# A change to a kernel

A Trainium2 kernel in Tile. Each change is traced through the code before it is run; then its result is given, and at the end why.

## The inputs

From the reference program:

~~~python
D_MODEL = 2048
BATCH = 1
SEQ = 256
DEPTH = 1
N_ATT_HEADS = 8
HEAD_DIM = 128
ATT_WIDTH = N_ATT_HEADS * HEAD_DIM
MOBA_BLOCK = 256
MOBA_TOPK = 3
Q_CHUNK = 128
N_SGU_GROUPS = 8
SGU_GROUP_DIM = 128
SGU_WIDTH = N_SGU_GROUPS * SGU_GROUP_DIM
SGU_CHUNK = 128
IN_SPLITS = (ATT_WIDTH, ATT_WIDTH, ATT_WIDTH, ATT_WIDTH,
             SGU_WIDTH, SGU_WIDTH, SGU_WIDTH,
             D_MODEL, D_MODEL)
IN_WIDTH = 4 * ATT_WIDTH + 3 * SGU_WIDTH + 2 * D_MODEL
EPS = 1e-6
NEG_INF = -1e30
kernel_name = "hybrid_moba_gmlp_gated_layer"
_drawn_inputs = setup_inputs
def setup_inputs(seed: int = 0) -> dict:
    key = jax.random.key(seed)
    ks = jax.random.split(key, 12)
    f32 = jnp.float32
    x = jax.random.normal(ks[0], (BATCH, SEQ, D_MODEL), f32)
    norm_g = 1.0 + 0.02 * jax.random.normal(ks[1], (DEPTH, D_MODEL), f32)
    w_in = jax.random.normal(ks[2], (DEPTH, D_MODEL, IN_WIDTH), f32) * D_MODEL ** -0.5
    q_norm_g = 1.0 + 0.02 * jax.random.normal(ks[3], (DEPTH, HEAD_DIM), f32)
    k_norm_g = 1.0 + 0.02 * jax.random.normal(ks[4], (DEPTH, HEAD_DIM), f32)
    sgu_norm_g = 1.0 + 0.02 * jax.random.normal(ks[5], (DEPTH, SGU_GROUP_DIM), f32)
    w_spatial = jax.random.normal(ks[6], (DEPTH, N_SGU_GROUPS, SGU_CHUNK, SGU_CHUNK), f32) * SGU_CHUNK ** -0.5
    b_spatial = 1.0 + 0.1 * jax.random.normal(ks[7], (DEPTH, N_SGU_GROUPS, SGU_CHUNK), f32)
    w_proj_a = jax.random.normal(ks[8], (DEPTH, ATT_WIDTH, D_MODEL), f32) * ATT_WIDTH ** -0.5
    w_proj_b = jax.random.normal(ks[9], (DEPTH, SGU_WIDTH, D_MODEL), f32) * SGU_WIDTH ** -0.5
    w_out = jax.random.normal(ks[10], (DEPTH, D_MODEL, D_MODEL), f32) * D_MODEL ** -0.5
    return {"x": x, "norm_g": norm_g, "w_in": w_in, "q_norm_g": q_norm_g,
            "k_norm_g": k_norm_g, "sgu_norm_g": sgu_norm_g, "w_spatial": w_spatial,
            "b_spatial": b_spatial, "w_proj_a": w_proj_a, "w_proj_b": w_proj_b,
            "w_out": w_out}
def setup_inputs(seed=0):
    import zlib
    import numpy as np
    out = dict(_drawn_inputs(seed))
    spreads = {}
    factors = {'norm_g': 6.342, 'q_norm_g': 8.0, 'k_norm_g': 8.0, 'sgu_norm_g': 8.0, 'b_spatial': 2.845}
    for name, (base, spread) in spreads.items():
        noise = np.random.default_rng([zlib.crc32(name.encode()), seed]).standard_normal(out[name].shape)
        drawn = base * np.exp(spread * noise) if base else spread * noise
        out[name] = __import__('jax').numpy.asarray(drawn.astype(out[name].dtype))
    for name, factor in factors.items():
        out[name] = (out[name] * factor).astype(out[name].dtype)
    return out
~~~

## The kernel

This version passes the check below.

~~~python
from contextlib import ExitStack
import numpy as np
import concourse.bacc as bacc
import concourse.bass as bass
import concourse.tile as tile
from concourse import mybir
from concourse.bass_utils import run_bass_kernel_spmd
from concourse.masks import make_identity
from concourse._compat import with_exitstack
F32 = mybir.dt.float32
F32R = mybir.dt.float32r
BF16 = mybir.dt.bfloat16
U8 = mybir.dt.uint8
AF = mybir.ActivationFunctionType
ALU = mybir.AluOpType
AX = mybir.AxisListType
P = 128
S = 256
D = 2048
KT = D // P
H = 8
EPS = 1e-6
NEG_INF = -1e30
ATT_SCALE = P ** -0.5
WORDS = 2048
B = 512
COLS = {"q": 0, "k": 1024, "v": 2048, "za": 3072, "ub": 4096, "vb": 5120, "zb": 6144,
        "ga": 7168, "gb": 9216}
SK = (0, 1, 2, 3)
MIXED = (4, 5, 0, 1, 6, 2, 3, 7)
GATE = (5, 0, 1, 6, 2, 3, 4, 7)
OUT = ((0, 1, 4, 2, 5, 3, 6, 7), (4, 0, 1, 5, 2, 3, 6, 7))
PLAIN = (0, 1, 2, 3, 4, 5, 6, 7)
NVEC = KT + 2 + H
def schedule():
    s = []
    def quad(name, c, order):
        s.extend(("quad", name, c, kp, n) for n, kp in enumerate(order))
    quad("q", 0, PLAIN)
    for name in ("k", "v", "za", "vb", "ub", "zb"):
        quad(name, 0, MIXED)
    for c in range(4):
        quad("g", c, GATE)
        s.extend(("proj", "proj", c, q, q) for q in range(4))
    for c in range(2):
        quad("out", c, OUT[c])
    return s
@with_exitstack
def hybrid_layer_kernel(
    ctx: ExitStack,
    tc: tile.TileContext,
    w: bass.AP,
    xT: bass.AP,
    x: bass.AP,
    wsT: bass.AP,
    sg: bass.AP,
    out: bass.AP,
):
    nc = tc.nc
    G = schedule()
    NG = len(G)
    const = ctx.enter_context(tc.tile_pool(name="const", bufs=1))
    big = ctx.enter_context(tc.tile_pool(name="big", bufs=10))
    unit = ctx.enter_context(tc.tile_pool(name="unit", bufs=10))
    wpool = ctx.enter_context(tc.tile_pool(name="wpool", bufs=6))
    small = ctx.enter_context(tc.tile_pool(name="small", bufs=4))
    psum = ctx.enter_context(tc.tile_pool(name="psum", bufs=1, space=bass.MemoryType.PSUM))
    def slot(dtype, name):
        return big.tile([P, WORDS], dtype, tag="big", name=name)
    def u(name, dtype=F32):
        return unit.tile([P, B], dtype, tag="u", name=name)
    def bank(b, name):
        return psum.tile([P, B], F32, tag=f"b{b}", name=name)
    def f(ap):
        return ap.bitcast(F32)
    raw, wh, wl, th, tl = {}, {}, {}, {}, {}
    def strassen(i):
        if i >= NG or G[i][0] != "quad" or G[i][1] == G[0][1]:
            return False
        return G[i][3] in SK or (G[i][1] == "g" and G[i][3] == 4)
    def load_piece(i, a, b):
        nc.sync.dma_start(raw[i][:, a:b], w[i, :, a:b])
    def new_raw(i):
        raw[i] = wpool.tile([P, WORDS], F32, tag="raw", bufs=5, name=f"raw{i}")
    def load(i, pieces=1):
        if i >= NG:
            return
        new_raw(i)
        n = WORDS // pieces
        for a in range(pieces):
            load_piece(i, a * n, (a + 1) * n)
    def halve(h, l, r):
        nc.scalar.copy(h, r)
        nc.vector.tensor_tensor(l, r, f(h), op=ALU.subtract)
    def split(i, pieces=1, js=None):
        if i >= NG:
            return
        r = raw[i]
        if not strassen(i):
            if i not in wh:
                wh[i] = wpool.tile([P, WORDS], F32R, tag="wh", bufs=3, name=f"wh{i}")
                wl[i] = wpool.tile([P, WORDS], F32R, tag="wl", bufs=3, name=f"wl{i}")
            n = WORDS // pieces
            for j in js or range(pieces):
                sl = slice(j * n, (j + 1) * n)
                halve(wh[i][:, sl], wl[i][:, sl], r[:, sl])
            return
        t = wpool.tile([P, WORDS], F32, tag="raw", bufs=5, name=f"t{i}")
        two = t[:, 0:2 * B].rearrange("p (a n) -> p a n", a=2)
        nc.vector.tensor_tensor(two, r[:, B:3 * B].rearrange("p (a n) -> p a n", a=2),
                                r[:, None, 0:B].to_broadcast([P, 2, B]), op=ALU.add)
        nc.vector.tensor_tensor(t[:, 2 * B:3 * B], t[:, 0:B], r[:, 2 * B:3 * B], op=ALU.add)
        nc.vector.tensor_tensor(t[:, 3 * B:], t[:, 2 * B:3 * B], r[:, 3 * B:], op=ALU.add)
        wh[i] = wpool.tile([P, 3 * B], F32R, tag="whp", bufs=3, name=f"whp{i}")
        wl[i] = wpool.tile([P, 3 * B], F32R, tag="wlp", bufs=2, name=f"wlp{i}")
        th[i] = wpool.tile([P, WORDS], F32R, tag="wh", bufs=3, name=f"th{i}")
        tl[i] = wpool.tile([P, WORDS], F32R, tag="wl", bufs=3, name=f"tl{i}")
        a, b = slice(0, 2 * B), slice(2 * B, WORDS)
        nc.scalar.copy(wh[i], r[:, B:])
        for sl in (a, b):
            nc.scalar.copy(th[i][:, sl], t[:, sl])
        nc.vector.tensor_tensor(wl[i], r[:, B:], f(wh[i]), op=ALU.subtract)
        for sl in (a, b):
            nc.vector.tensor_tensor(tl[i][:, sl], t[:, sl], f(th[i][:, sl]), op=ALU.subtract)
    X = {}
    def heads(ap):
        return ap.rearrange("p (h d) -> p h d", d=P)
    xv = const.tile([P, NVEC + S], F32, name="xv")
    vec = xv[:, 0:NVEC]
    xt = [slot(F32, f"xt{i}").rearrange("p (k t) -> p k t", t=S) for i in range(2)]
    xh, xl = [], []
    def load_x(p0, p1):
        nc.sync.dma_start(xt[p0 // 8][:, p0 % 8:(p1 - 1) % 8 + 1, :],
                          xT[:, NVEC + p0 * S:NVEC + p1 * S].rearrange("p (k t) -> p k t", t=S))
    new_raw(0)
    nc.sync.dma_start(xv, xT[:, 0:NVEC + S])
    load_piece(0, 0, B)
    load_piece(0, B, 2 * B)
    load_x(1, 2)
    load_piece(0, 2 * B, WORDS)
    load_x(2, 4)
    load(1, pieces=2)
    load_x(4, 8)
    load(2, pieces=2)
    load_x(8, 10)
    load(3, pieces=2)
    load_x(10, 12)
    load_x(12, 16)
    xn = [slot(F32, f"xnat{m}") for m in range(2)]
    def load_nat():
        for m in range(2):
            nc.sync.dma_start(xn[m], x[m * P:(m + 1) * P, :])
    for i in range(2):
        xh.append(slot(F32R, f"xuh{i}").rearrange("p (k t) -> p k t", t=S))
        xl.append(slot(F32R, f"xul{i}").rearrange("p (k t) -> p k t", t=S))
    warm = unit.tile([P, B], BF16, tag="u", name="warm")
    nc.vector.memset(warm, 0.0)
    ps_w = bank(0, "ps_w")
    for _ in range(8):
        nc.tensor.matmul(ps_w, warm[:, 0:P], warm, start=True, stop=True)
    def split_x(kp, js=None):
        i, a = kp // 4, 2 * (kp % 4)
        for j in js or range(2):
            src = xv[:, NVEC:] if kp + j == 0 else xt[i][:, a + j, :]
            nc.scalar.activation(xt[i][:, a + j, :], src, AF.Copy, scale=vec[:, 2 * kp + j:2 * kp + j + 1])
        sl = slice(a + js[0], a + js[0] + 1) if js else slice(a, a + 2)
        src = xt[i][:, sl, :]
        nc.scalar.copy(xh[i][:, sl, :], src)
        nc.vector.tensor_tensor(xl[i][:, sl, :], src, f(xh[i][:, sl, :]), op=ALU.subtract)
    ident = const.tile([P, P], F32, name="ident")
    make_identity(nc, ident)
    mhalf = const.tile([P, 8], F32, name="mhalf")
    nc.gpsimd.memset(mhalf, -0.5)
    ninf = const.tile([P, 1], F32, name="ninf")
    nc.gpsimd.memset(ninf, NEG_INF)
    tri_f = u("tri_f").rearrange("p (h t) -> p h t", t=P)
    nc.gpsimd.memset(tri_f, 1.0)
    nc.gpsimd.affine_select(out=tri_f, in_=tri_f, pattern=[[0, 4], [1, P]], base=0,
                            channel_multiplier=-1, compare_op=ALU.is_gt, fill=0.0)
    tri = const.tile([P, 4, P], U8, name="tri")
    nc.gpsimd.tensor_copy(tri, tri_f)
    gain = const.tile([P, P], F32, name="gain")
    def load_mix():
        X["ws"] = [u(f"ws{c}") for c in range(2)]
        for c in range(2):
            t = heads(X["ws"][c])
            nc.sync.dma_start(t, wsT[:, 4 * c:4 * c + 4, :])
            nc.gpsimd.affine_select(out=t, in_=t, pattern=[[0, 4], [1, P]], base=0,
                                    channel_multiplier=-1, compare_op=ALU.is_ge, fill=0.0)
        nc.sync.dma_start(gain, bass.AP(tensor=sg.tensor, offset=sg.offset, ap=[[0, P], [1, P]]))
    rstd = const.tile([P, 2], F32, name="rstd")
    ssum = const.tile([P, 2], F32, name="ssum")
    def rsqrt(dst, src, n, count):
        ms = small.tile([P, 8], F32, tag="ms", name="ms")
        nc.vector.tensor_scalar(ms[:, :n], src, 1.0 / count, EPS, op0=ALU.mult, op1=ALU.add)
        nc.gpsimd.tensor_tensor(dst, ms[:, :n], mhalf[:, :n], op=ALU.pow)
    def stats():
        for m in range(2):
            nc.scalar.activation(xn[m], xn[m], AF.Square, accum_out=ssum[:, m:m + 1])
        rsqrt(rstd, ssum, 2, D)
    def spare(t):
        return t.rearrange("p (k h) t -> p k h t", h=2)[:, :, 0, P:]
    def forms_4():
        Fs = u("F4").rearrange("p (a k t) -> p a k t", a=4, t=P)
        four_forms(Fs, xt[1][:, 0:2, :])
        X["F4"] = Fs[:, :, 0]
    def halves_4():
        nc.scalar.copy(spare(xh[0]), X["F4"])
        nc.vector.tensor_tensor(spare(xl[0]), X["F4"], f(spare(xh[0])), op=ALU.subtract)
    def forms(src, name):
        Fs = slot(F32, f"F{name}").rearrange("p (a k t) -> p a k t", a=4, t=P)
        four_forms(Fs, src)
        X["F", name] = Fs
    def four_forms(Fs, src):
        X4 = src.rearrange("p (k h) t -> p k h t", h=2)
        a11, a12, a21, a22 = X4[:, :, 0, 0:P], X4[:, :, 1, 0:P], X4[:, :, 0, P:], X4[:, :, 1, P:]
        F = [Fs[:, a] for a in range(4)]
        nc.vector.tensor_tensor(F[0], a22, a21, op=ALU.subtract)
        nc.vector.scalar_tensor_tensor(F[1], F[0], -1.0, a11, op0=ALU.mult, op1=ALU.subtract)
        nc.vector.tensor_tensor(F[2], a11, a21, op=ALU.subtract)
        nc.vector.tensor_tensor(F[3], a12, F[1], op=ALU.add)
    def halves_f(name):
        Fh = X["Fh", name] = slot(F32R, f"Fh{name}").rearrange("p (a k t) -> p a k t", a=4, t=P)
        Fl = X["Fl", name] = slot(F32R, f"Fl{name}").rearrange("p (a k t) -> p a k t", a=4, t=P)
        nc.scalar.copy(Fh, X["F", name])
        nc.vector.tensor_tensor(Fl, X["F", name], f(Fh), op=ALU.subtract)
    def three(acc, hi, lo, bh, bl, start, stop, first=False):
        order = ((lo, bh), (hi, bh), (hi, bl))
        if first:
            order = ((hi, bh), (lo, bh), (hi, bl))
        for n, (a, b) in enumerate(order):
            nc.tensor.matmul(acc, a, b, start=(start and n == 0), stop=(stop and n == 2))
    BLK = {"12": 0, "11": 1, "22": 2, "21": 3}
    def direct(L, hs, ls, i, kp, start, stop):
        t, a = kp // 4, 2 * (kp % 4)
        order = [(c, kh) for c in range(4) for kh in range(2)]
        if i == 0:
            order = [(c, kh) for kh in range(2) for col in (1, 0) for c in (col, 2 + col)]
        for c, kh in order:
            r, col = c // 2, c % 2
            hi = hs[t][:, a + kh, r * P:(r + 1) * P]
            lo = ls[t][:, a + kh, r * P:(r + 1) * P]
            o = BLK[f"{kh + 1}{col + 1}"] * B
            three(L[c], hi, lo, wh[i][:, o:o + B], wl[i][:, o:o + B], start[c == 3] and kh == 0, stop and kh == 1,
                  first=(i == 0))
    def seven(E, L, i, kp, first, last, started, hs, ls, Fh, Fl):
        a = 2 * (kp % 4)
        def A(kh, r):
            return hs[kp // 4][:, a + kh, r * P:(r + 1) * P], ls[kp // 4][:, a + kh, r * P:(r + 1) * P]
        def Fm(n):
            if kp == 4:
                return spare(hs[0])[:, n], spare(ls[0])[:, n]
            return Fh[:, n, kp, :], Fl[:, n, kp, :]
        def W(b):
            o = (BLK[b] - 1) * B
            return wh[i][:, o:o + B], wl[i][:, o:o + B]
        def T(n):
            return th[i][:, n * B:(n + 1) * B], tl[i][:, n * B:(n + 1) * B]
        for acc, (hi, lo), (bh, bl) in ((L[0], A(1, 0), W("21")), (L[1], Fm(3), W("22")), (E[0], A(0, 0), W("11")),
                                       (E[3], Fm(0), T(0)), (E[2], Fm(2), T(1)), (E[1], Fm(1), T(2)),
                                       (L[2], A(1, 1), T(3))):
            three(acc, hi, lo, bh, bl, first if any(acc is e for e in E) else not started, last and any(acc is e for e in E))
    def early(E, name, res=None):
        c11, h, c22, c12 = (u(f"{name}_{n}") for n in ("c11", "h", "c22", "c12"))
        nc.scalar.copy(c11, E[0])
        nc.vector.tensor_tensor(h, E[1], c11, op=ALU.add)
        nc.vector.tensor_tensor(c12, E[3], h, op=ALU.add)
        nc.vector.tensor_tensor(h, E[2], h, op=ALU.add)
        nc.vector.tensor_tensor(c22, E[3], h, op=ALU.add)
        if res:
            for t, r, op in ((c11, res[0], ALU.add), (c12, res[1], ALU.subtract), (h, res[2], ALU.add),
                             (c22, res[3], ALU.subtract)):
                nc.vector.tensor_tensor(t, t, r, op=op)
        return c11, c12, h, c22
    def final_one(L, e, j, sl=slice(0, B)):
        nc.vector.tensor_tensor(e[j][:, sl], L[j][:, sl], e[j][:, sl], op=ALU.subtract if j % 2 else ALU.add)
    def final(L, e):
        for j in range(4):
            final_one(L, e, j)
        c11, c12, h, c22 = e
        return [[c11, c12], [h, c22]]
    def sums(C, name):
        for m in range(2):
            for c in range(2):
                ss = small.tile([P, 4], F32, tag="ss", bufs=8, name="ss")
                junk = u("junk")
                scale = rstd[:, m:m + 1] if name == "k" else 1.0
                for h in range(4):
                    nc.scalar.activation(junk[:, h * P:(h + 1) * P], C[m][c][:, h * P:(h + 1) * P], AF.Square,
                                         scale=scale, accum_out=ss[:, h:h + 1])
                rs = small.tile([P, 4], F32, tag="rs", bufs=8, name="rs")
                rsqrt(rs, ss, 4, P)
                if name == "k":
                    nc.vector.tensor_scalar(rs, rs, scale, None, op0=ALU.mult)
                X["rs", name, m, c] = rs
    def norm_qk(name):
        C = X[name]
        for m in range(2):
            for c in range(2):
                for h in range(4):
                    sl = C[m][c][:, h * P:(h + 1) * P]
                    nc.scalar.activation(sl, sl, AF.Copy, scale=X["rs", name, m, c][:, h:h + 1])
    def norm_v():
        C = X["vb"]
        for m in range(2):
            for c in range(2):
                for h in range(4):
                    sl = C[m][c][:, h * P:(h + 1) * P]
                    nc.scalar.activation(sl, sl, AF.Copy, scale=X["rs", "vb", m, c][:, h:h + 1])
                t = heads(C[m][c])
                nc.vector.tensor_tensor(t, t, gain[:, None, :].to_broadcast([P, 4, P]), op=ALU.mult)
    def func(name, fn):
        for m in range(2):
            for c in range(2):
                nc.scalar.activation(X[name][m][c], X[name][m][c], fn, scale=rstd[:, m:m + 1])
    def transpose4(b, src, name):
        ps = bank(b, name)
        for h in range(4):
            nc.tensor.transpose(ps[:, h * P:(h + 1) * P], src[:, h * P:(h + 1) * P], ident)
        return ps.rearrange("p (h t) -> p h t", t=P)
    def turn_qk(name, banks):
        dst = X[name + "T"] = slot(F32, name + "T").rearrange("p (h t) -> p h t", t=S)
        col = KT + (0 if name == "q" else 1)
        for n, (m, c) in enumerate(((0, 0), (1, 0), (0, 1), (1, 1))):
            ps = transpose4(banks[n], X[name][m][c], f"ps_{name}T{m}{c}")
            nc.scalar.activation(dst[:, 4 * c:4 * c + 4, m * P:(m + 1) * P], ps, AF.Copy, scale=vec[:, col:col + 1])
    def score(banks):
        X["S1"] = slot(F32, "S1").rearrange("p (h t) -> p h t", t=S)
        for hg in range(2):
            X["S0", hg] = u(f"S0{hg}").rearrange("p (h t) -> p h t", t=P)
        qT, kT = X["qT"], X["kT"]
        n = 0
        for hg in range(2):
            for c, b in ((0, 0), (1, 0), (1, 1)):
                ps = bank(banks[n % 4], f"ps_s{c}{hg}{b}")
                n += 1
                for h in range(4):
                    nc.tensor.matmul(ps[:, h * P:(h + 1) * P], qT[:, 4 * hg + h, c * P:(c + 1) * P],
                                     kT[:, 4 * hg + h, b * P:(b + 1) * P], start=True, stop=True)
                pv = ps.rearrange("p (h t) -> p h t", t=P)
                dst = X["S0", hg] if c == 0 else X["S1"][:, 4 * hg:4 * hg + 4, b * P:(b + 1) * P]
                nc.scalar.copy(dst, pv)
                if b == c:
                    nc.vector.copy_predicated(dst, tri, ninf[:, None, :].to_broadcast([P, 4, P]))
    def softmax(hg):
        for c in range(2):
            s = X["S0", hg] if c == 0 else X["S1"][:, 4 * hg:4 * hg + 4, :]
            mx = small.tile([P, 4], F32, tag="mx", name="mx")
            nc.vector.reduce_max(mx, s, axis=AX.X)
            nm = small.tile([P, 4], F32, tag="nm", name="nm")
            nc.vector.tensor_scalar_mul(nm, mx, -ATT_SCALE)
            sm = small.tile([P, 4], F32, tag="sm", name="sm")
            for h in range(4):
                nc.scalar.activation(s[:, h, :], s[:, h, :], AF.Exp, bias=nm[:, h:h + 1], scale=ATT_SCALE,
                                     accum_out=sm[:, h:h + 1])
            rc = X["rc", c, hg] = small.tile([P, 4], F32, tag="rc", bufs=4, name="rc")
            nc.vector.reciprocal(rc, sm)
    def turn_p(hg, banks):
        pt = X["PT", hg] = slot(F32, f"PT{hg}")[:, 0:12 * P].rearrange("p (n h t) -> p n h t", n=3, t=P)
        for n, (c, b) in enumerate(((0, 0), (1, 0), (1, 1))):
            s = X["S0", hg] if c == 0 else X["S1"][:, 4 * hg:4 * hg + 4, :]
            ps = bank(banks[n], f"ps_p{hg}{n}")
            for h in range(4):
                nc.tensor.transpose(ps[:, h * P:(h + 1) * P], s[:, h, b * P:(b + 1) * P], ident)
            nc.scalar.activation(pt[:, n], ps.rearrange("p (h t) -> p h t", t=P), AF.Copy, scale=rstd[:, b:b + 1])
    def attend(hg, banks):
        v, pt = X["v"], X["PT", hg]
        for c in range(2):
            ps = bank(banks[c], f"ps_a{hg}{c}")
            for h in range(4):
                sl = slice(h * P, (h + 1) * P)
                nc.tensor.matmul(ps[:, sl], pt[:, c, h, :], v[0][hg][:, sl], start=True, stop=(c == 0))
                if c == 1:
                    nc.tensor.matmul(ps[:, sl], pt[:, 2, h, :], v[1][hg][:, sl], start=False, stop=True)
            za = X["za"][c][hg]
            for h in range(4):
                sl = slice(h * P, (h + 1) * P)
                nc.scalar.activation(za[:, sl], za[:, sl], AF.Copy, scale=X["rc", c, hg][:, h:h + 1])
            with tc.high_priority():
                nc.vector.tensor_tensor(za, ps, za, op=ALU.mult)
    def mix(banks):
        for c in range(2):
            for m in range(2):
                vn = X["vb"][m][c]
                ps = bank(banks[2 * c + m], f"ps_m{c}{m}")
                for j in range(4):
                    sl = slice(j * P, (j + 1) * P)
                    nc.tensor.matmul(ps[:, sl], X["ws"][c][:, sl], vn[:, sl], start=True, stop=True)
                for j in range(4):
                    sl = slice(j * P, (j + 1) * P)
                    g = KT + 2 + 4 * c + j
                    nc.scalar.activation(vn[:, sl], ps[:, sl], AF.Identity, bias=vec[:, g:g + 1])
    def spatial():
        for m in range(2):
            for c in range(2):
                nc.vector.tensor_tensor(X["ub"][m][c], X["ub"][m][c], X["vb"][m][c], op=ALU.mult)
    def gate_b():
        for m in range(2):
            for c in range(2):
                nc.vector.tensor_tensor(X["zb"][m][c], X["zb"][m][c], X["ub"][m][c], op=ALU.mult)
    def halves(dst_h, dst_l, ps):
        nc.scalar.copy(dst_h, ps)
        nc.vector.tensor_tensor(dst_l, ps, f(dst_h), op=ALU.subtract)
    def turn_z(name, banks):
        X[name + "h"] = slot(F32R, name + "h").rearrange("p (k t) -> p k t", t=S)
        X[name + "l"] = slot(F32R, name + "l").rearrange("p (k t) -> p k t", t=S)
        for n, (m, c) in enumerate(((0, 0), (1, 0), (0, 1), (1, 1))):
            ps = transpose4(banks[n % len(banks)], X[name][m][c], f"ps_{name}{m}{c}")
            d = (slice(None), slice(4 * c, 4 * c + 4), slice(m * P, (m + 1) * P))
            halves(X[name + "h"][d], X[name + "l"][d], ps)
    def turn_m(c, banks):
        i = c % 2
        for a in ("mh", "ml") + (("mf",) if i == 0 else ()):
            if (a, i) not in X:
                X[a, i] = slot(F32 if a == "mf" else F32R, f"{a}{i}").rearrange("p (k t) -> p k t", t=S)
        for m in range(2):
            ps = transpose4(banks[m % len(banks)], X["m", c][m], f"ps_mT{c}{m}")
            d = (slice(None), slice(c // 2, 8, 2), slice(m * P, (m + 1) * P))
            if i == 0:
                nc.scalar.copy(X["mf", i][d], ps)
            if i == 0 and c == 0 and m == 1:
                continue
            halves(X["mh", i][d], X["ml", i][d], ps)
    def merge(c, Y):
        g = X["g", c]
        for m in range(2):
            nc.vector.tensor_tensor(g[m][0], Y[m], g[m][0], op=ALU.mult)
        for m in range(2):
            nc.vector.tensor_tensor(g[m][1], Y[2 + m], g[m][1], op=ALU.mult)
            nc.vector.tensor_tensor(g[m][0], g[m][0], g[m][1], op=ALU.add)
        X["m", c] = [g[0][0], g[1][0]]
    def mm_rows(acc, hl, i, kts, k0, first, last, by_row=False):
        order = [(kk, m) for kk in range(4) for m in range(2)]
        if by_row:
            order = [(kk, m) for m in range(2) for kk in range(4)]
        for kk, m in order:
            hi, lo = hl(k0 + kk, m)
            three(acc[m], hi, lo, wh[i][:, kk * B:(kk + 1) * B], wl[i][:, kk * B:(kk + 1) * B],
                  first and kk == 0, last and kk == 3)
    xres = {}
    def load_res(c):
        xres[c] = [u(f"xres{c}{j}") for j in range(4)]
        for j, t in enumerate(xres[c]):
            m, o = j // 2, (2 * c + j % 2) * B
            nc.scalar.dma_start(t, x[m * P:(m + 1) * P, o:o + B])
    def post_out(c, L, e):
        for j in range(4):
            m, o = j // 2, (2 * c + j % 2) * B
            pieces = 2 if (c, j) == (1, 3) else 1
            n = B // pieces
            for a in range(pieces):
                sl = slice(a * n, (a + 1) * n)
                final_one(L, e, j, sl)
                nc.sync.dma_start(out[m * P:(m + 1) * P, o + a * n:o + (a + 1) * n], e[j][:, sl])
    first = {}
    for i, g in enumerate(G):
        first.setdefault((g[1], g[2]), i)
    later = {}
    def at(i, fn, *a):
        later.setdefault(i, []).append((fn, a))
    free = {}
    def aux(fn, *a, n0=0, n1=4):
        fn(*a, free["banks"][n0:n1])
    i0 = first["q", 0]
    at(i0 + 3, load_nat)
    at(i0 + 4, forms_4)
    at(i0 + 5, lambda: forms(xt[0], "x"))
    at(i0 + 5, stats)
    at(i0 + 6, halves_f, "x")
    at(i0 + 20, halves_4)
    i0 = first["k", 0]
    at(i0 + 1, sums, None, "q")
    at(i0 + 3, norm_qk, "q")
    i0 = first["v", 0]
    at(i0 + 0, turn_qk, "q", None)
    at(i0 + 1, sums, None, "k")
    at(i0 + 3, norm_qk, "k")
    i0 = first["za", 0]
    at(i0 + 0, turn_qk, "k", None)
    at(i0 + 1, score, None)
    at(i0 + 2, softmax, 0)
    at(i0 + 2, softmax, 1)
    i0 = first["vb", 0]
    at(i0 + 0, turn_p, 0, None)
    at(i0 + 0, turn_p, 1, None)
    at(i0 + 0, func, "za", AF.Silu)
    at(i0 + 1, attend, 0, None)
    at(i0 + 1, attend, 1, None)
    at(i0 + 3, load_mix)
    i0 = first["ub", 0]
    at(i0 + 0, turn_z, "za", None)
    at(i0 + 1, func, "vb", AF.Gelu_apprx_tanh)
    at(i0 + 2, sums, None, "vb")
    at(i0 + 4, norm_v)
    i0 = first["zb", 0]
    at(i0 + 0, mix, None)
    at(i0 + 1, func, "ub", AF.Gelu_apprx_tanh)
    at(i0 + 2, spatial)
    i0 = first["g", 0]
    at(i0 + 1, func, "zb", AF.Silu)
    at(i0 + 6, gate_b)
    at(first["proj", 0] + 0, turn_z, "zb", "late")
    at(first["proj", 3] + 1, turn_m, 0, "L01")
    at(first["proj", 3] + 1, turn_m, 2, "L23")
    at(first["proj", 3] + 2, lambda: forms(X["mf", 0], "m"))
    at(first["proj", 3] + 2, halves_f, "m")
    at(first["proj", 3] + 2, turn_m, 1, "L01")
    at(first["out", 0] + 0, turn_m, 3, "L3")
    at(first["out", 0] + 0, load_res, 0)
    at(first["out", 1] - 1, load_res, 1)
    ordered = ExitStack()
    ordered.enter_context(tc.manual_schedule(engines={mybir.EngineType.Activation, mybir.EngineType.DVE}))
    split_x(0, [0])
    split(0, 4, [0])
    split(0, 4, [1])
    split_x(0, [1])
    split(0, 4, [2])
    split(0, 4, [3])
    for kp in range(1, 4):
        split_x(kp)
        if kp < 2:
            split(kp, 4)
    def fac(name):
        if name == "out":
            return [X.get(("mh", i)) for i in range(2)], [X.get(("ml", i)) for i in range(2)]
        return xh, xl
    def direct22(i):
        return any(not strassen(j) for j in range(i - G[i][4], i))
    E, L = [0, 2, 4, 3], [1, 5, 6, 7]
    e = None
    for i, (kind, name, c, kp, n) in enumerate(G):
        if i == 8:
            ordered.close()
        if i:
            load(i + 3)
        split(i + 2, 2 if i < 2 else 1)
        if i < 4:
            split_x(i + 4)
        plain = i < 8
        if kind == "quad":
            if n == 0:
                if i and G[i - 1][0] == "quad":
                    E, L = L, E
                Lt = [bank(b, f"acc_{name}{c}_{j}") for j, b in enumerate(L[:3])]
                Et = None
            if len(Lt) == 3 and (plain or not strassen(i)):
                Lt.append(bank(L[3], f"acc_{name}{c}_3"))
            if strassen(i) and Et is None:
                Et = [bank(b, f"seven_{name}{c}_{j}") for j, b in enumerate(E)]
            if strassen(i):
                last = 4 if name == "g" else SK[-1]
                f8 = "m" if name == "out" else "x"
                seven(Et, Lt, i, kp, kp == SK[0], kp == last, n > 0, *fac(name), X["Fh", f8], X["Fl", f8])
                if kp == last:
                    e = early(Et, f"{name}{c}", xres.get(c) if name == "out" else None)
            else:
                direct(Lt, *fac(name), i, kp, (n == 0, not direct22(i)), n == 7)
            if n == 7:
                if plain:
                    X[name] = [[u(f"{name}{m}{j}") for j in range(2)] for m in range(2)]
                    for j in range(4):
                        nc.scalar.activation(X[name][j // 2][j % 2], Lt[j], AF.Copy, scale=rstd[:, j // 2:j // 2 + 1])
                elif name == "out":
                    post_out(c, Lt, e)
                elif name == "g":
                    X["g", c] = final(Lt, e)
                    for m in range(2):
                        for j in range(2):
                            nc.scalar.activation(X["g", c][m][j], X["g", c][m][j], AF.Sigmoid, scale=rstd[:, m:m + 1])
                else:
                    X[name] = final(Lt, e)
        elif kind == "proj":
            if n % 2 == 0:
                Y = (Y if n else []) + [bank(E[n + m], f"y{n}_{c}{m}") for m in range(2)]
            z = ("za", "zb")[n // 2]
            def hl(k, m):
                return (X[z + "h"][:, k, m * P:(m + 1) * P], X[z + "l"][:, k, m * P:(m + 1) * P])
            mm_rows(Y[n // 2 * 2:], hl, i, None, 4 * (n % 2), n % 2 == 0, n % 2 == 1)
            if n == 3:
                merge(c, Y)
        for fn, a in later.pop(i, []):
            a = list(a)
            if fn is sums:
                a[0] = X[a[1]]
            elif a and fn in (turn_qk, score, turn_p, attend, turn_z, mix, turn_m):
                if a[-1] is None:
                    a[-1] = list(E)
                    if fn is turn_p and a[0] == 1:
                        a[-1] = [E[3], E[0], E[1]]
                    if fn is attend:
                        a[-1] = E[2 * a[0]:]
                elif a[-1] == "late":
                    a[-1] = E[2:4] + L[0:2]
                elif a[-1] == "L01":
                    a[-1] = L[0:2]
                elif a[-1] == "L23":
                    a[-1] = L[2:4]
                elif a[-1] == "L3":
                    a[-1] = L[3:4]
            fn(*a)
def weight_stream(w_in, w_proj_a, w_proj_b, w_out):
    g = []
    wi = w_in.reshape(KT, P, -1)
    wo = w_out.reshape(KT, P, -1)
    pa = w_proj_a.reshape(8, P, -1)
    pb = w_proj_b.reshape(8, P, -1)
    for kind, name, c, kp, n in schedule():
        if kind == "quad":
            if name == "g":
                c0 = [COLS["ga"] + c * B, COLS["gb"] + c * B]
            elif name == "out":
                c0 = [2 * c * B, (2 * c + 1) * B]
            else:
                c0 = [COLS[name], COLS[name] + B]
            src = wo if name == "out" else wi
            blk = {f"{a + 1}{b + 1}": src[kp + 8 * a, :, c0[b]:c0[b] + B] for a in range(2) for b in range(2)}
            g.append(np.concatenate([blk["12"], blk["11"], blk["22"], blk["21"]], axis=1))
        else:
            q = n % 2
            g.append((pa, pb)[n // 2][4 * q:4 * q + 4, :, c * B:(c + 1) * B].transpose(1, 0, 2).reshape(P, WORDS))
    return np.ascontiguousarray(np.stack(g))
def kernel(x, norm_g, w_in, q_norm_g, k_norm_g, sgu_norm_g, w_spatial, b_spatial,
           w_proj_a, w_proj_b, w_out):
    x = np.asarray(x)
    xs = x[0]
    pair = [kp + 8 * h for kp in range(8) for h in range(2)]
    ins = {
        "w": weight_stream(*(np.asarray(a)[0] for a in (w_in, w_proj_a, w_proj_b, w_out))),
        "xT": np.ascontiguousarray(np.concatenate(
            [np.asarray(norm_g)[0].reshape(KT, P)[pair].T, np.asarray(q_norm_g)[0][:, None],
             np.asarray(k_norm_g)[0][:, None], np.asarray(b_spatial)[0].T,
             xs.reshape(S, KT, P)[:, pair].transpose(2, 1, 0).reshape(P, KT * S)], axis=1)),
        "x": np.ascontiguousarray(xs),
        "wsT": np.ascontiguousarray(np.asarray(w_spatial)[0].transpose(2, 0, 1)),
        "sg": np.ascontiguousarray(np.asarray(sgu_norm_g)[0]),
    }
    nc = bacc.Bacc("TRN2", target_bir_lowering=False, num_devices=1, dynamic_dma_scratch_size=1024)
    args = [nc.dram_tensor(f"in_{n}", a.shape, mybir.dt.from_np(a.dtype), kind="ExternalInput").ap()
            for n, a in ins.items()]
    args.append(nc.dram_tensor("out_0", (S, D), F32, kind="ExternalOutput").ap())
    with tile.TileContext(nc) as tc:
        hybrid_layer_kernel(tc, *args)
    r = run_bass_kernel_spmd(nc, [{f"in_{n}": a for n, a in ins.items()}], core_ids=[0])
    return r.results[0]["out_0"].reshape(x.shape)
~~~

## The check

Each version is built for the chip and then run in the instruction-level simulator with its race detector on. The run must end, and the outputs must be finite and agree with the reference within bounds. A version can fail by a data race, a semaphore race, a deadlock, NaN or inf, wrong values, a read of memory that it has not written, or a refusal by the build. The simulator fills memory that was never written with NaN and refuses most reads of bytes that still belong to an earlier tile. Tile gives a tile its slot at its first write; tiles of one tag take their slots in the order in which the code first writes them, while other ready work may be reordered; a deadlock over slots is found when the kernel is built.

## Change 1, to the kernel above

~~~diff
--- before.py
+++ after.py
@@ -28,9 +28,11 @@
         "ga": 7168, "gb": 9216}
 SK = (0, 1, 2, 3)
 MIXED = (4, 5, 0, 1, 6, 2, 3, 7)
+LATE = (5, 6, 0, 1, 2, 3, 4, 7)
 GATE = (5, 0, 1, 6, 2, 3, 4, 7)
 OUT = ((0, 1, 4, 2, 5, 3, 6, 7), (4, 0, 1, 5, 2, 3, 6, 7))
 PLAIN = (0, 1, 2, 3, 4, 5, 6, 7)
+FIVE = ("k", "vb", "g")
 NVEC = KT + 2 + H
 def schedule():
     s = []
@@ -38,7 +40,7 @@
         s.extend(("quad", name, c, kp, n) for n, kp in enumerate(order))
     quad("q", 0, PLAIN)
     for name in ("k", "v", "za", "vb", "ub", "zb"):
-        quad(name, 0, MIXED)
+        quad(name, 0, {"k": GATE, "vb": LATE}.get(name, MIXED))
     for c in range(4):
         quad("g", c, GATE)
         s.extend(("proj", "proj", c, q, q) for q in range(4))
@@ -77,7 +79,7 @@
     def strassen(i):
         if i >= NG or G[i][0] != "quad" or G[i][1] == G[0][1]:
             return False
-        return G[i][3] in SK or (G[i][1] == "g" and G[i][3] == 4)
+        return G[i][3] in SK or (G[i][1] in FIVE and G[i][3] == 4)
     def load_piece(i, a, b):
         nc.sync.dma_start(raw[i][:, a:b], w[i, :, a:b])
     def new_raw(i):
@@ -467,7 +469,7 @@
     at(i0 + 5, lambda: forms(xt[0], "x"))
     at(i0 + 5, stats)
     at(i0 + 6, halves_f, "x")
-    at(i0 + 20, halves_4)
+    at(i0 + 8, halves_4)
     i0 = first["k", 0]
     at(i0 + 1, sums, None, "q")
     at(i0 + 3, norm_qk, "q")
@@ -548,7 +550,7 @@
             if strassen(i) and Et is None:
                 Et = [bank(b, f"seven_{name}{c}_{j}") for j, b in enumerate(E)]
             if strassen(i):
-                last = 4 if name == "g" else SK[-1]
+                last = 4 if name in FIVE else SK[-1]
                 f8 = "m" if name == "out" else "x"
                 seven(Et, Lt, i, kp, kp == SK[0], kp == last, n > 0, *fac(name), X["Fh", f8], X["Fl", f8])
                 if kp == last:
~~~

### Trace

1. The diff by hunk.
- `LATE = (5, 6, 0, 1, 2, 3, 4, 7)` and `FIVE = ("k", "vb", "g")` are new constants.
- `schedule`: quad "k" (i=8..15) takes the GATE order and quad "vb" (i=32..39) takes LATE; `weight_stream` follows `schedule()`.
- `strassen`: kp=4 becomes a seven-product step for k (i=14) and vb (i=38). This touches tags raw, whp, wlp, wh, wl, banks E and L, and `spare(xh[0])`, `spare(xl[0])`.
- `halves_4` moves from after i=20 to after i=8; the life of `F4` (tag "u") shortens.
- `last = 4` for k and vb moves `early` to n=6.

2. Writer of the new read. For `kp == 4`, `Fm` returns `spare(hs[0])[:, n]`. The first such read is now at i=14. `halves_4` is traced at the end of i=8, so the write comes first. Its source `F4` is written by `forms_4` after i=4. It reads `xt[1][:, 0:2, :]`, which `split_x(4)` scaled at i=0.

3. Does `halves_4` destroy data still needed? `spare` is `[:, :, 0, P:]`: even indices of `xh[0]`, tokens 128..255, the a21 block for kp 0..3. `direct` reads it at r=1, kh=0 when kp<4, which happens only in quad q, i=0..3. Later quads run kp 0..3 through `seven`, which reads `A(1, 0)`, `A(0, 0)` and `A(1, 1)`, never `A(0, 1)`. `forms(xt[0], "x")` reads `xt`, not `xh`. The overwrite is traced after the readers at i≤3, and Tile's tracking of write-after-read on the tile orders it.

4. Accumulation flags, k in order 5,0,1,6,2,3,4,7.
- n=0, kp5 direct: start `(True, not direct22(8))`. The range is empty, so all four L banks start.
- n=1, kp0: `first` starts the E banks; L gets `not started` = False.
- n=3, kp6: `direct22` sees i=8 direct, so no restart of L[3].
- n=6, kp4: `last` stops E, and `early` runs.
- n=7, kp7 direct: stop, then `final`. All eight kp appear once.

5. Flags for vb in order 5,6,0,1,2,3,4,7. At n=0 all L banks start. At n=1, kp6, start is `(False, False)` because `direct22(33)` sees i=32. At n=2, kp0 starts E. Steps n=3..6 accumulate, and `early` follows n=6. Each accumulator has its own bank tag, so the `first_mm` clearing described in the Trainium skill, "PSUM — Partial Sum Buffer", touches no other open group.

6. Do auxiliary users of the E banks meet `Et`? In vb, `turn_p` runs after n=0 and `attend` after n=1, both on `list(E)`. LATE puts the first Strassen step at n=2, i=34, where `Et` is created after both are traced. Their readers need `S0`, `S1`, `PT`, `v` and `za`, all produced before i=34. In k the only hooks are `sums` and `norm_qk`, which use no bank, so `Et` at n=1 is free of conflict. `turn_qk("q")` after i=16 takes k's L banks after `final` has read them. `turn_z("za")` after i=40 takes vb's L banks in the same way.

7. Forms available earlier? `seven` now first runs at i=9 instead of i=10 and needs `X["Fh", "x"]`, written by `halves_f` after i=6. The name exists in time.

8. Weight slots under longer Strassen runs. k has runs i=9,10 and 12,13,14. vb has a run of five, i=34..38.
- wlp, bufs=2: `split(i+2)` is traced at iteration i, before `seven(i)`. `wlp{i+2}` needs the slot of `wlp{i}`, freed by the PE matmuls of `seven(i)`. Those need `th`, `tl`, `whp` and `wlp` of i, written two iterations earlier. No VectorE instruction traced after `split(i+2)` is needed, so there is no cycle at i=34, 35 or 36.
- At i=36 (`split(38)`), `seven(36)` has `Et` already.
- At i=34, `Et` needs `attend`'s VectorE multiply, traced at i=33, ahead of `split(36)`.
- whp, wh, wl with bufs=3 hold i, i+1, i+2.

9. Tag raw, bufs=5. The write order runs raw{i+3}, t{i+2}, raw{i+4}, t{i+3}. For i=34: raw37, t36, raw38, t37, raw39, t38. The tile five allocations back from t37 is raw36 (after which come t35, raw37, t36, raw38), whose last reader is `split(36)`, traced earlier. t35 is freed by `split(35)`. No tile waits on its own split.

10. Tag "u", bufs=10. `early` allocates four tiles later than before (k at i=14, vb at i=38), and `F4` is freed at i=8 instead of i=20. At k's `early`, q's four tiles plus four new ones make 8. At vb's `early`, v and S0 are dead after i=33, leaving za 4, ws 2 and four new tiles: exactly 10. `ws` now precedes those four, and za is freed by `turn_z` at i=40. The total fits, as `junk` next appears at i=42.

11. The manual ScalarE/VectorE order closes at i=8. Inside it only `split(8)` (kp5, direct) and `split(9)` (kp0, now Strassen, at i=7) change. th9 takes wh6's slot, freed by `direct(6)`, whose inputs come earlier.

12. No fault was found. The riskiest new access is the earlier overwrite of `spare(xh[0])`; the `A` calls in `seven` close it, since none reads `A(0, 1)`. The tightest remaining point is tag "u" at exactly 10 at i=38. The forecast is a pass.

Verdict before the run: it passes the check (chance of passing: 80 in 100).

### Result

The version passed the check. It also gave the right result on a Trainium2 chip.

## Why change 1 passed

A near version deadlocked:

~~~text
DeadlockException: Deadlock detected!
Tile ps_a00_1718 (needed by I-1719, InstMatmult from kernel.py::373) is waiting for a slot of tag 'b0' of pool 'psum' (bufs=1); all of that tag's slots are held by seven_vb0_0_1693.
Tile ps_a01_1728 (needed by I-1729, InstMatmult from kernel.py::373) is waiting for a slot of tag 'b2' of pool 'psum' (bufs=1); all of that tag's slots are held by seven_vb0_1_1694.
Tile ps_a10_1742 (needed by I-1743, InstMatmult from kernel.py::373) is waiting for a slot of tag 'b4' of pool 'psum' (bufs=1); all of that tag's slots are held by seven_vb0_2_1695.
[cut]
~~~

From that version to this one:

~~~diff
--- before.py
+++ after.py
@@ -29,4 +29,5 @@
 SK = (0, 1, 2, 3)
 MIXED = (4, 5, 0, 1, 6, 2, 3, 7)
+LATE = (5, 6, 0, 1, 2, 3, 4, 7)
 GATE = (5, 0, 1, 6, 2, 3, 4, 7)
 OUT = ((0, 1, 4, 2, 5, 3, 6, 7), (4, 0, 1, 5, 2, 3, 6, 7))
@@ -40,5 +41,5 @@
     quad("q", 0, PLAIN)
     for name in ("k", "v", "za", "vb", "ub", "zb"):
-        quad(name, 0, GATE if name in FIVE else MIXED)
+        quad(name, 0, {"k": GATE, "vb": LATE}.get(name, MIXED))
     for c in range(4):
         quad("g", c, GATE)
~~~

The most fragile place is quad "vb", where `Et` and `attend` share the E banks, each a PSUM tag with `bufs=1`. By the code, `attend` is traced at `first["vb", 0] + 1`, after i=33, on `E[2 * a[0]:]`. `Et` is created at the quad's first Strassen step, and its tiles are released only once `early` has read them, at n=6.

In the near version vb took `GATE`, so kp0 fell at i=33 and `seven_vb0_0`, `seven_vb0_1` and `seven_vb0_2` took b0, b2 and b4 before `attend`. The message shows it: `ps_a00` waits for b0, held by `seven_vb0_0`. The message is cut before the cycle closes. The code closes it: `early` needs four "u" tiles, and the ten slots are held by `v` (4), `za` (4) and `ws` (2). None of these is released before `early` unless `attend` has run. The build found this deadlock, so no program came of it.

`LATE = (5, 6, 0, 1, 2, 3, 4, 7)` opens with two direct steps, so `Et` appears at i=34, after `attend`. `MIXED` protected the original kernel the same way, with kp0 at n=2. Quad "k" can take `GATE` because its hooks, `halves_4`, `sums` and `norm_qk`, use no bank. The rule comes from the code and the message.

The trace in hindsight. Step 6 decided it: `Et` for vb is created at i=34, after `turn_p` and `attend` have used the E banks. The near version's deadlock shows this was the real risk; step 12 instead named the overwrite of `spare(xh[0])` as riskiest. Step 9's count holds: in the order raw36, t35, raw37, t36, raw38, t37, five back from t37 is raw36. Steps 1 and 10 are wrong that `early` moves later and that `ws` only now precedes its tiles: `MIXED` has kp3 at n=6, so `early` already ran at i=14 and i=38, after `load_mix` at i=35 in the case of vb. Step 6 left out `halves_4`, now a hook at i=8 in quad k; it uses no bank. The pass settles the count of 10 in tag "u".

To carry over. When a change reorders a quad so that long-lived accumulators open earlier, list every hook traced in that window that takes the same single-slot PSUM tags. Check that each one is traced before the accumulators are first written.
